# A change to a kernel

A Trainium2 kernel in Tile. Each change is traced through the code before it is run; then its result is given, and at the end why.

## The inputs

From the reference program:

~~~python
D_MODEL = 1024
BATCH = 1
SEQ = 2048
DEPTH = 1
GRID_W = 64
CTX_LEN = 256
D_MIX = D_MODEL
EPS = 1e-6
A_GROUPS = 4
A_WIDTH = D_MIX // 2
A_GROUP_DIM = A_WIDTH // A_GROUPS
CHUNK_A = 128
ROWS_PER_CHUNK = CHUNK_A // GRID_W
B_HEADS = 4
B_WIDTH = D_MIX - A_WIDTH
B_DV = B_WIDTH // B_HEADS
B_DK = B_DV // 2
B_KEY_WIDTH = B_HEADS * B_DK
GATE_RANK = 16
GATE_TAU = 16.0
CHUNK_B = 64
N_GROUPS = 8
EXPERTS_PER_GROUP = 8
N_EXPERTS = N_GROUPS * EXPERTS_PER_GROUP
TOP_K = 2
D_EXPERT = D_MODEL // 2
MOE_BLOCK = 128
OFF_AU = 0
OFF_AV = OFF_AU + A_WIDTH
OFF_BQ = OFF_AV + A_WIDTH
OFF_BR = OFF_BQ + B_KEY_WIDTH
OFF_BK = OFF_BR + B_WIDTH
OFF_BV = OFF_BK + B_KEY_WIDTH
OFF_BG = OFF_BV + B_WIDTH
D_IN = OFF_BG + 2 * GATE_RANK
kernel_name = 'hymba_gmlp_gla_hmoe_dit'
_drawn_inputs = setup_inputs
def setup_inputs(seed: int = 0) -> dict:
    key = jax.random.key(seed)
    ks = jax.random.split(key, 32)
    L, D = DEPTH, D_MODEL
    nrm = lambda k, shape, s: jax.random.normal(k, shape, jnp.float32) * s
    return {
        'x': nrm(ks[0], (BATCH, SEQ, D), 1.0),
        'c': nrm(ks[1], (BATCH, D), 1.0),
        'ctx': nrm(ks[2], (BATCH, CTX_LEN, D), 1.0),
        'c_ctx': nrm(ks[3], (D,), 1.0),
        'w_mod': nrm(ks[4], (L, D, 6 * D), 0.5 * D ** -0.5),
        'b_mod': nrm(ks[5], (L, 6 * D), 0.01),
        'g_norm1': 1.0 + nrm(ks[6], (L, D), 0.01),
        'w_in': nrm(ks[7], (L, D, D_IN), D ** -0.5),
        'ln_v_g': 1.0 + nrm(ks[8], (L, A_WIDTH), 0.01),
        'ln_v_b': nrm(ks[9], (L, A_WIDTH), 0.01),
        'w_sp': nrm(ks[10], (L, A_GROUPS, CHUNK_A, CHUNK_A), CHUNK_A ** -0.5),
        'b_sp': 1.0 + nrm(ks[11], (L, A_GROUPS, CHUNK_A), 0.01),
        'w_gate_up': nrm(ks[12], (L, 2, GATE_RANK, B_KEY_WIDTH), GATE_RANK ** -0.5),
        'b_gate': nrm(ks[13], (L, 2, B_KEY_WIDTH), 0.01),
        'g_gla': 1.0 + nrm(ks[14], (L, B_WIDTH), 0.01),
        'w_out': nrm(ks[15], (L, D_MIX, D), D_MIX ** -0.5),
        'g_norm2': 1.0 + nrm(ks[16], (L, D), 0.01),
        'w_router_g': nrm(ks[17], (L, D, N_GROUPS), D ** -0.5),
        'b_router_g': nrm(ks[18], (L, N_GROUPS), 0.01),
        'w_router_e': nrm(ks[19], (L, D, N_EXPERTS), D ** -0.5),
        'b_router_e': nrm(ks[20], (L, N_EXPERTS), 0.01),
        'w1': nrm(ks[21], (L, N_EXPERTS, D, D_EXPERT), D ** -0.5),
        'w3': nrm(ks[22], (L, N_EXPERTS, D, D_EXPERT), D ** -0.5),
        'w2': nrm(ks[23], (L, N_EXPERTS, D_EXPERT, D), D_EXPERT ** -0.5),
        'g_final': 1.0 + nrm(ks[24], (D,), 0.01),
    }
def setup_inputs(seed=0):
    import zlib
    import numpy as np
    out = dict(_drawn_inputs(seed))
    spreads = {}
    factors = {'ctx': 6.405,
     'c_ctx': 8.0,
     'b_mod': 4.192,
     'g_norm1': 8.0,
     'ln_v_g': 8.0,
     'ln_v_b': 8.0,
     'b_sp': 8.0,
     'b_gate': 8.0,
     'g_gla': 8.0,
     'g_norm2': 8.0,
     'b_router_g': 8.0,
     'b_router_e': 25.258,
     'g_final': 31.505}
    for name, (base, spread) in spreads.items():
        noise = np.random.default_rng([zlib.crc32(name.encode()), seed]).standard_normal(out[name].shape)
        drawn = base * np.exp(spread * noise) if base else spread * noise
        out[name] = __import__('jax').numpy.asarray(drawn.astype(out[name].dtype))
    for name, factor in factors.items():
        out[name] = (out[name] * factor).astype(out[name].dtype)
    return out
~~~

## The kernel

This version passes the check below. Parts that the changes do not touch are left out, as marked.

~~~python
from contextlib import ExitStack
from itertools import islice, zip_longest
import concourse.bass as bass
import concourse.tile as tile
from concourse import mybir
from concourse._compat import with_exitstack
F32 = mybir.dt.float32
F32R = mybir.dt.float32r
BF = mybir.dt.bfloat16
I32 = mybir.dt.int32
U32 = mybir.dt.uint32
AF = mybir.ActivationFunctionType
OP = mybir.AluOpType
AX = mybir.AxisListType
P = 128
S, D, LC = 2048, 1024, 256
KD = D // P
NT, NCT = S // P, LC // P
NP, NCP = NT // 2, NCT // 2
H, DK, DV, CB = 4, 64, 128, 64
G, NE, EG, F = 8, 64, 8, 512
KF = F // P
EPS = 1e-6
RS_C = 2.0 ** -65.56
@with_exitstack
def kernel_body(ctx: ExitStack, tc: tile.TileContext, a: dict, out: bass.AP):
    nc = tc.nc
    vec, act, pool, pe, sp = nc.vector, nc.scalar, nc.gpsimd, nc.tensor, nc.sync
    ctx.enter_context(tc.manual_schedule())
    const = ctx.enter_context(tc.tile_pool(name="const", bufs=1))
    dram = ctx.enter_context(tc.tile_pool(name="dram", bufs=1, space=bass.MemoryType.DRAM))
    ps1 = ExitStack()
    psp = ps1.enter_context(tc.tile_pool(name="ps", bufs=1, space=bass.MemoryType.PSUM))
    wa = ctx.enter_context(tc.tile_pool(name="wa", bufs=14))
    wb = ctx.enter_context(tc.tile_pool(name="wb", bufs=16))
    p1s = ExitStack()
    p1k = p1s.enter_context(tc.tile_pool(name="p1k", bufs=1))
    p1x = p1s.enter_context(tc.tile_pool(name="p1x", bufs=4))
    NB = {"tp": 2, "mm": 4, "aux": 2}
    def pt(tag, shape, name):
        return psp.tile(list(shape), F32, name=name, tag=tag, bufs=NB[tag])
    def dt(name, shape):
        return dram.tile(list(shape), F32, name=name)
# ... lines 44 to 52 left out
    def rsqrt(sm, dst, src, scale, n):
        x = sm.tile([P, n], F32, name="rs_x", tag=f"rs_x{n}", bufs=2)
        t = sm.tile([P, n], F32, name="rs_t", tag=f"rs_t{n}", bufs=2)
        vec.tensor_scalar(x, src, scale, EPS, op0=OP.mult, op1=OP.add)
        vec.tensor_scalar(t.bitcast(I32), x.bitcast(I32), 1, 0x7FFFFFFF,
                          op0=OP.logical_shift_right, op1=OP.bitwise_xor)
        vec.tensor_scalar(dst, t, RS_C, None, op0=OP.mult)
        for _ in range(3):
            vec.scalar_tensor_tensor(t, dst, -0.5, dst, op0=OP.mult, op1=OP.mult)
            vec.tensor_tensor(t, t, x, op=OP.mult)
            vec.scalar_tensor_tensor(dst, t, 1.5, dst, op0=OP.add, op1=OP.mult)
    def split_w(raw, hi, lo):
        act.activation(hi, raw, AF.Copy)
        vec.tensor_tensor(lo, raw, hi.bitcast(F32), op=OP.subtract)
    def mm3(o, lh, ll, wh, wl, start, stop):
        pe.matmul(o, lh, wh, start=start, stop=False)
        pe.matmul(o, lh, wl, start=False, stop=False)
        pe.matmul(o, ll, wh, start=False, stop=stop)
    def wraw(stg, src, n, per, cols, tag="x", bufs=2):
        out_ = []
        for k0 in range(0, n, per):
            m = min(per, n - k0)
            raw = stg.tile([P, m, cols], F32, name="raw", tag=tag, bufs=bufs)
            sp.dma_start(out=raw, in_=src[:, k0:k0 + m])
            out_.append(raw)
        return out_
    def wsplit1(raw, wp, hs, ls):
        m, cols = raw.shape[1], raw.shape[2]
        hi = wp.tile([P, m, cols], F32R, name="hi", tag="w")
        lo = wp.tile([P, m, cols], F32R, name="lo", tag="w")
        split_w(raw, hi, lo)
        hs += [hi[:, i] for i in range(m)]
        ls += [lo[:, i] for i in range(m)]
    def cload(name, shape, src=None, dt=F32, p=const):
        t = p.tile(list(shape), dt, name=name)
        sp.dma_start(out=t, in_=a[name] if src is None else src)
        return t
    es = ExitStack()
    wk = es.enter_context(tc.tile_pool(name="p1a", bufs=1))
    XT = {}
    def xload(pr):
        isc = pr < 0
        XT[pr] = []
        for t in range(2):
            x = wk.tile([P, D], F32, name="x", tag="x", bufs=2)
            r0 = (2 * (pr + NCP if isc else pr) + t) * P
            sp.dma_start(out=x, in_=(a["ctx"] if isc else a["x"])[r0:r0 + P])
            XT[pr].append(x)
    cs = cload("cs", [P, KD, 2])
    sig = const.tile([P, KD, 2], F32, name="sig")
    act.activation(sig, cs, AF.Silu)
    aT = const.tile([P, KD, 2], F32, name="aT")
    shT = const.tile([P, KD, 2], F32, name="shT")
    mrow = wa.tile([2, 2, 512], F32, name="mrow0", tag="w"), wa.tile([2, 2, 512], F32, name="mrow1", tag="w")
    bmod = wa.tile([2, D], F32, name="bmod0", tag="w"), wa.tile([2, D], F32, name="bmod1", tag="w")
    mtile = [wb.tile([P, D], F32, name="wt", tag="w") for _ in range(2 * KD)]
    for i in range(2 * KD):
        if i == 15:
            raw_kg = wraw(wb, a["w_kg"], KD, 3, 288, "w", 16)
        sp.dma_start(out=mtile[i], in_=a["w_modA"][i // KD, i % KD])
        if i == 6:
            sp.dma_start(out=bmod[0], in_=a["b_mod"][:, 0:D].to_broadcast([2, D]))
        if i == 13:
            xload(-NCP)
    sp.dma_start(out=bmod[1], in_=a["b_mod"][:, D:2 * D].to_broadcast([2, D]))
    g1T = cload("g1T", [P, KD], p=p1k)
    cst = cload("cst", [P, 7 * P])
    ident, tri_f, tri_b, str_f, str_b, low, ones = (cst[:, i * P:(i + 1) * P] for i in range(7))
    raw_v = wraw(wb, a["w_v"], KD, 2, 512, "w", 16)
    trs = wk.tile([P, 4, P], F32R, name="trs")
    pool.tensor_copy(trs.rearrange("p t c -> p (t c)"), cst[:, P:5 * P])
    trir, strr = [trs[:, 0], trs[:, 1]], [trs[:, 2], trs[:, 3]]
    chm = cload("chm", [P, 2], p=p1k)
    wuw = wk.tile([98, H, 2, DK], F32, name="wuw", tag="la")
    pool.memset(wuw, 0.0)
    for d in range(2):
        for i in range(3):
            sp.dma_start(out=wuw[32 * i + 16 * d:32 * i + 16 * d + 16, :, d, :],
                         in_=a["w_gate_up"][d].rearrange("r (h k) -> r h k", h=H))
        sp.dma_start(out=wuw[96:98, :, d, :],
                     in_=a["b_gate"][d:d + 1].rearrange("r (h k) -> r h k", h=H).to_broadcast([2, H, DK]))
    wuw = wuw.rearrange("r h d k -> r (h d k)")
    wup = wk.tile([98, 512], F32R, name="wup")
    wuh = wk.tile([98, 512], F32R, name="wuh", tag="lah")
    isb = wk.tile([98, 2], F32, name="isb")
    pool.memset(isb[:, 0:1], 0.0)
    pool.memset(isb[:, 1:2], 1.0)
    pool.memset(isb[96:97, 0:1], 1.0)
    pool.memset(isb[96:97, 1:2], 0.0)
    dec = p1k.tile([P, 2 * (NT + NCT), H], F32, name="dec")
    qh, ql, rh, rl = [], [], [], []
    kgh, kgl, vh, vl, uh, ul, ah, al = ([] for _ in range(8))
    zgT = [wk.tile([98, P], F32R, name=f"zgT{i}") for i in range(2)]
    for z in zgT:
        vec.memset(z[96:98].bitcast(F32), 1.0)
    sf = [wk.tile([64, 512], F32, name=f"sf{i}") for i in range(2)]
    vec.memset(sf[0], 0.0)
    tt = wk.tile([P, 4, P], F32, name="tt")
    wsp = wk.tile([P, 4, P], F32, name="wsp")
    lng = wk.tile([P, 4], F32, name="lng")
    nsf = 0
    SSQ = {}
    def xsq(pr):
        ss = SSQ[pr] = wk.tile([P, 2], F32, name="ss", tag="ss")
        for t in range(2):
            sq = wk.tile([P, D], BF, name="sq", tag="ke")
            act.activation(sq, XT[pr][t], AF.Square, accum_out=ss[:, t:t + 1])
    def xnorm(pr):
        rs = wk.tile([P, 2], F32, name="rs", tag="rs")
        rsqrt(wk, rs, SSQ[pr], 1.0 / D, 2)
        for t in range(2):
            vec.tensor_scalar(XT[pr][t], XT[pr][t], rs[:, t:t + 1], None, op0=OP.mult)
    XH, XL = {}, {}
    def xhl_new(pr, g):
        for X, n in ((XH, "xh"), (XL, "xl")):
            if g == 0:
                X[pr] = []
            X[pr].append(p1x.tile([P, 2, 256], F32R, name=n, tag=n))
        return XH[pr][-1], XL[pr][-1]
    def xtr(pr, g):
        isc = pr < 0
        xh, xl = xhl_new(pr, g)
        tp = pt("tp", [P, 2, 256], "tp")
        for i in range(2):
            for t in range(2):
                c = 2 * g + i
                pe.transpose(tp[:, i, t * P:(t + 1) * P], XT[pr][t][:, c * P:(c + 1) * P], ident)
        xf = wk.tile([P, 2, 256], F32, name="xf", tag="xf", bufs=2)
        j = 1 if isc else 0
        for i in range(2):
            c = 2 * g + i
            act.activation(xf[:, i], tp[:, i], AF.Identity, bias=shT[:, c, j:j + 1], scale=aT[:, c, j:j + 1])
        vec.tensor_copy(xh, xf)
        vec.tensor_tensor(xl, xf, xh.bitcast(F32), op=OP.subtract)
        if not isc:
            pool.dma_start(out=xD[pr, :, 2 * g:2 * g + 2], in_=xf)
    LHL = {}
    KG, PV, KZ, VV, LA, PB, PR, KDt, KE = ({} for _ in range(9))
    def lhs(pr, t, k):
        ts = slice(t * P, (t + 1) * P)
        return XH[pr][k // 2][:, k % 2, ts], XL[pr][k // 2][:, k % 2, ts]
    def kv_mm(pr, t, k0, k1):
# ... lines 195 to 202 left out
        if k1 == KD:
            kz = KZ[ti] = wk.tile([P, 352], F32, name="kz", tag="kz", bufs=2)
            act.activation(kz[:, 0:288], KG[ti], AF.Copy)
            zh = wk.tile([P, 32], F32R, name="zh", tag="zh")
# ... lines 207 to 209 left out
            VV[ti] = wk.tile([P, 512], F32, name="vv", tag="vv", bufs=2)
# ... lines 211 to 213 left out
    def zg_t(ti):
        pz = pt("tp", [96, P], "pz")
        pe.transpose(pz, KZ[ti][:, 256:352], ident)
        vec.tensor_copy(zgT[ti % 2][0:96], pz)
    def lg_mm(ti):
        lg = pt("aux", [P, 512], "lg")
        pe.matmul(lg, zgT[ti % 2], wup, start=True, stop=True)
        LA[ti] = wk.tile([P, 512], F32, name="la", tag="la")
        e1 = wk.tile([P, 512], F32, name="e1", tag="e1")
        act.activation(e1, lg, AF.Abs)
        act.activation(e1, e1, AF.Exp, scale=-1.0)
        act.activation(e1, e1, AF.Ln, bias=1.0)
        vec.scalar_tensor_tensor(LA[ti], lg, 0.0, e1, op0=OP.min, op1=OP.subtract)
        LHL[ti] = [wk.tile([P, 512], F32R, name=n, tag=n) for n in ("lah", "lal")]
        split_w(LA[ti], *LHL[ti])
    def pb_mm(ti):
# ... lines 230 to 233 left out
        def sums(ps, tri):
            for d in range(2):
                for i in range(2):
                    pe.matmul(ps[:, d], tri[d], lav[i][:, d], start=i == 0, stop=i == 1)
        pr_ = pt("aux", [P, 2, H, DK], "pr_")
        sums(pr_, strr)
        if not isc:
# ... lines 241 to 246 left out
        if not isc:
            en = wk.tile([P, 2, H, DK], F32, name="en", tag="e1")
            act.activation(en, pb, AF.Exp, scale=-1.0)
            KE[ti] = wk.tile([P, H, 2, DK], F32, name="ke", tag="ke")
            for d in range(2):
                vec.tensor_tensor(KE[ti][:, :, d], kk, en[:, d], op=OP.mult)
        er = wk.tile([P, 2, H, DK], F32, name="er", tag="er")
        act.activation(er, pr_, AF.Exp)
        KDt[ti] = wk.tile([P, H, 2, DK], F32, name="kd", tag="kd")
        for d in range(2):
            vec.tensor_tensor(KDt[ti][:, :, d], kk, er[:, d], op=OP.mult)
        if not isc:
            eb = wk.tile([P, 512], F32, name="eb", tag="lal")
# ... lines 260 to 262 left out
    def pk_tr(ti):
        pk = pt("tp", [P, 512], "pk")
        for h in range(H):
            pe.transpose(pk[:, h * P:(h + 1) * P], KE[ti][:, h].rearrange("p d k -> p (d k)"), ident)
        kt = wk.tile([P, 512], F32, name="kt", tag="er")
        vec.tensor_copy(kt, pk)
        pool.dma_start(out=kveD[ti, :, 0:512], in_=kt)
    def pkv_mm(ti):
        nonlocal nsf
        ci = 2 * (ti + NCT)
        pkvs = [pt("aux", [P, 512], "pkv") for _ in range(2)]
        for h in range(H):
            hs = slice(h * P, (h + 1) * P)
            for c in range(2):
                cc = slice(64 * c, 64 * c + 64)
                pe.matmul(pkvs[c][:, hs], KDt[ti][cc, h].rearrange("p d k -> p (d k)"), VV[ti][cc, hs],
                          start=True, stop=True)
        for c in range(2):
# ... lines 281 to 285 left out
            kb = wk.tile([P, 512], F32, name="kb", tag="kb", bufs=2)
            act.activation(kb[64:128], pkv[64:128], AF.Copy)
            pool.dma_start(out=kvbD[ci + c], in_=kb[64:128])
            for h in range(H):
                hs = slice(h * P, (h + 1) * P)
                vec.scalar_tensor_tensor(s1[:, hs], s0[:, hs], dec[0:64, ci + c, h:h + 1], pkv[0:64, hs],
                                         op0=OP.mult, op1=OP.add)
    sc = [p1k.tile([P, 512], F32, name=f"sc{i}") for i in range(2)]
    pool.memset(sc[0][64:128], 0.0)
    nsb = 0
    def back(ci, tag="kbb"):
        nonlocal nsb
        s0, s1 = sc[nsb % len(sc)], sc[(nsb + 1) % len(sc)]
        nsb += 1
        kb = wk.tile([P, 512], F32, name="kbb", tag=tag, bufs=2)
        sp.dma_start(out=kb[64:128], in_=kvbD[ci])
        for h in range(H):
            hs = slice(h * P, (h + 1) * P)
            pool.tensor_scalar(s1[64:128, hs], s0[64:128, hs], dec[64:128, ci, h:h + 1], None, op0=OP.mult)
        pool.tensor_tensor(s1[64:128], s1[64:128], kb[64:128], op=OP.add)
    T = NT - 1
    PU, PAV, GU, GA = {}, {}, {}, {}
    def u_mm(pr, cp, i):
        if i == 0:
            PU[pr, cp] = pt("mm", [P, 2, 256], "pu")
        cs_ = slice((2 * cp + i) * P, (2 * cp + i + 1) * P)
        for k in range(KD):
            mm3(PU[pr, cp][:, i], uh[k][:, cs_], ul[k][:, cs_], XH[pr][k // 2][:, k % 2], XL[pr][k // 2][:, k % 2],
                k == 0, k == KD - 1)
    def u_gelu(pr, cp):
        GU[cp] = wk.tile([P, 2, 256], F32, name="gu", tag="gu", bufs=2)
        act.activation(GU[cp], PU[pr, cp], AF.Gelu_apprx_tanh)
    def av_mm(pr, t, k0, k1):
        if k0 == 0:
            PAV[t] = pt("mm", [P, 512], "pav")
        for k in range(k0, k1):
            lh, ll = lhs(pr, t, k)
            mm3(PAV[t], lh, ll, ah[k], al[k], k == 0, k == KD - 1)
    def av_ln(t):
        ga = GA[t] = wk.tile([P, 4, P], F32, name="ga", tag="ga", bufs=2)
        act.activation(ga, PAV[t], AF.Gelu_apprx_tanh)
        st = wk.tile([P, 4, 6], F32, name="st", tag="st")
        mv = wk.tile([P, 4, 2], F32, name="mv", tag="mv")
        for g in range(4):
            vec.bn_stats(st[:, g], ga[:, g])
        for g in range(4):
            vec.bn_aggr(mv[:, g], st[:, g])
        rs = wk.tile([P, 4], F32, name="rs4", tag="rs4")
        rsqrt(wk, rs, mv[:, :, 1], 1.0, 4)
        for g in range(4):
            vec.tensor_scalar(ga[:, g], ga[:, g], mv[:, g, 0:1], rs[:, g:g + 1], op0=OP.subtract, op1=OP.mult)
    def psx_mm(pr, t):
        ti, ga = 2 * pr + t, GA[t]
        ts = slice(t * P, (t + 1) * P)
        psx = pt("aux", [P, 4, P], "psx")
        for g in range(4):
            pe.matmul(psx[:, g], ga[:, g], wsp[:, g], start=True, stop=True)
        if ti < T:
            mf = wk.tile([P, 4, P], F32, name="mf", tag="mf")
        else:
            mf = wb.tile([P, 4, P], F32, name="mf", tag="w")
        for g in range(4):
            vec.scalar_tensor_tensor(mf[:, g], psx[:, g], lng[:, g:g + 1], tt[:, g], op0=OP.mult, op1=OP.add)
        for cp in range(2):
            vec.tensor_tensor(mf[:, 2 * cp:2 * cp + 2], mf[:, 2 * cp:2 * cp + 2], GU[cp][:, :, ts], op=OP.mult)
        (pool if ti < T else act).dma_start(out=mxD[ti, :, 0:4], in_=mf)
    act.preload_act_table_set("natural_log_exp_and_others")
    xsq(-1)
    pm = {}
    for half in range(2):
        for j in range(2):
            pm[j] = pt("mm", [P, 512], "pm")
        for k in range(KD):
            for j in range(2):
                pe.matmul(pm[j][0:2], sig[:, k], mtile[half * KD + k][:, j * 512:(j + 1) * 512],
                          start=k == 0, stop=k == KD - 1)
        for j in range(2):
            vec.tensor_tensor(mrow[half][:, j], pm[j][0:2], bmod[half][:, j * 512:(j + 1) * 512], op=OP.add)
        if half == 0:
            xnorm(-1)
            for i in range(2):
                wsplit1(raw_kg[i], wa, kgh, kgl)
    pmt = pt("aux", [P, 16, 2], "pmt")
    for c in range(16):
        pe.transpose(pmt[:, c], mrow[c // 8][:, (c // 4) % 2, (c % 4) * P:(c % 4 + 1) * P], ident[0:2, 0:2])
    wsplit1(raw_kg[2], wa, kgh, kgl)
    vec.tensor_copy(shT, pmt[:, 0:KD])
    vec.scalar_tensor_tensor(aT, pmt[:, KD:], 1.0, g1T[:, :, None].to_broadcast([P, KD, 2]), op0=OP.add, op1=OP.mult)
    for g in range(4):
        wsplit1(raw_v[g], wa, vh, vl)
        xtr(-1, g)
    pool.tensor_copy(wup[0:64], wuw[0:64])
    pool.tensor_copy(wuh, wuw)
    pool.tensor_tensor(wuw[64:98], wuw[64:98], wuh[64:98].bitcast(F32), op=OP.subtract)
    pool.tensor_scalar(wuw[64:98], wuw[64:98], isb[64:98, 1:2], None, op0=OP.mult)
    vec.scalar_tensor_tensor(wup[64:98], wuh[64:98].bitcast(F32), isb[64:98, 0:1], wuw[64:98], op0=OP.mult, op1=OP.add)
    xload(0)
    raw_ua = []
    def ua_load(i):
        src, k = (a["w_u"], i) if i < KD else (a["w_av"], i - KD)
        raw = wk.tile([P, 512], F32, name="raw", tag="gu" if i % 4 < 2 else "ga", bufs=2)
        sp.dma_start(out=raw, in_=src[:, k])
        raw_ua.append(raw)
    def ua_split(i):
        hs, ls = (uh, ul) if i < 4 else (ah, al)
        hi = wb.tile([P, 2, 512], F32R, name="hi", tag="w")
        lo = wb.tile([P, 2, 512], F32R, name="lo", tag="w")
        for j in range(2):
            split_w(raw_ua[2 * i + j], hi[:, j], lo[:, j])
            hs.append(hi[:, j])
            ls.append(lo[:, j])
    lnb = wk.tile([P, 512], F32, name="lnb", tag="er")
    bsp = wk.tile([1, 512], F32, name="bsp", tag="mf")
    sp.dma_start(out=wsp, in_=a["w_spT"])
    sp.dma_start(out=lng, in_=a["lngT"])
    sp.dma_start(out=lnb, in_=a["ln_v_b"].to_broadcast([P, 512]))
    sp.dma_start(out=bsp, in_=a["b_sp"])
    for i in range(2 * KD):
        ua_load(i)
    t0, t1 = -2, -1
    kv_mm(-1, 0, 0, KD)
    xsq(0)
    zg_t(t0)
    ua_split(0)
    xnorm(0)
    kv_mm(-1, 1, 0, 4)
    lg_mm(t0)
    ua_split(1)
    kv_mm(-1, 1, 4, KD)
    ptt = pt("aux", [P, 4, P], "ptt")
    for g in range(4):
        pe.matmul(ptt[:, g], lnb[:, g * P:(g + 1) * P], wsp[:, g], start=True, stop=False)
# ... lines 418 to 434 left out
    for pr in range(NP):
# ... lines 436 to 462 left out
        else:
            for raw in raw_q:
                wsplit1(raw, wa, qh, ql)
        u_mm(pr, 0, 1)
        lg_mm(t1)
# ... lines 468 to 470 left out
        if not nx:
            for raw in raw_r[0:2]:
                wsplit1(raw, wa, rh, rl)
        u_mm(pr, 1, 1)
        pb_mm(t1)
        if not nx:
            for raw in raw_r[2:4]:
                wsplit1(raw, wa, rh, rl)
        u_gelu(pr, 0)
        u_gelu(pr, 1)
# ... lines 481 to 504 left out
    QP, RP, KVE, SS = {}, {}, {}, {T: [None, None]}
    def c_s0(ti, c):
        SS[ti][c] = sc[nsb % len(sc)]
        sp.dma_start(out=SS[ti][c][0:64], in_=sD[2 * ti + c])
    def c_kv(ti):
        if ti == T:
            KVE[ti] = [wb.tile([P, 512], F32, name=f"kve{i}", tag="w") for i in range(3)]
        else:
            KVE[ti] = [wk.tile([P, 512], F32, name=f"kve{i}", tag=f"kve{i}", bufs=2) for i in range(3)]
        for i in (2, 0, 1):
            sp.dma_start(out=KVE[ti][i], in_=kveD[ti, :, i * 512:(i + 1) * 512])
    def q_mm(ti):
        QP[ti] = pt("mm", [P, 256], "pq")
        for k in range(KD):
            mm3(QP[ti], *lhs(ti // 2, ti % 2, k), qh[k], ql[k], k == 0, k == KD - 1)
    def r_mm(ti, k0, k1):
        if k0 == 0:
            RP[ti] = pt("mm", [P, 512], "prr")
        for k in range(k0, k1):
            mm3(RP[ti], *lhs(ti // 2, ti % 2, k), rh[k], rl[k], k == 0, k == KD - 1)
# ... lines 525 to 540 left out
    W, WT = {}, []
    NW, NR = 25, 28
    def wload(n, eng=sp):
        for m in range(len(W), min(n, len(seq))):
            if m < NR:
                WT.append((wa if m < 14 else wb if m < NW else wk).tile([P, D], F32, name=f"we{m}", tag="w" if m < NW else f"we{m}"))
            e, k = seq[m]
            W[e, k] = WT[m % NR]
            eng.dma_start(out=W[e, k], in_=a["w_e"][e, :, k * D:(k + 1) * D])
    es = ExitStack()
    wk = es.enter_context(tc.tile_pool(name="p1c", bufs=1))
    atf = wk.tile([P, H, P], F32, name="atf")
    atb = wk.tile([P, H, P], F32, name="atb")
    pool.memset(atf, 0.0)
    pool.memset(atb, 0.0)
    sc += [wk.tile([P, 512], F32, name=f"sc{i}") for i in range(2, 5)]
    nsb = 1
    back(2 * (T + NCT))
    QE, QT, AT, SR, PO, BO, XF = ({} for _ in range(7))
    def c_x(pr):
        XF[pr] = []
        for i in range(2):
            xf = wk.tile([P, 4, 256], F32, name="xfc", tag="x", bufs=2)
            sp.dma_start(out=xf, in_=xD[pr, :, 4 * i:4 * i + 4])
            XF[pr].append(xf)
    def c_split(pr, g):
        split_w(XF[pr][g // 2][:, 2 * (g % 2):2 * (g % 2) + 2], *xhl_new(pr, g))
    def c_st(ti):
        SS[ti] = [None, None]
        for c in (1, 0):
            c_s0(ti, c)
            if 2 * ti + c:
                back(2 * (ti + NCT) + c)
    def c_q(ti):
        pq = QP[ti]
        qe = QE[ti] = wk.tile([P, H, 2, DK], F32, name="qe", tag="qe")
        ebv = KVE[ti][2].rearrange("p (d h k) -> p d h k", d=2, h=H)
        for d in range(2):
            vec.scalar_tensor_tensor(qe[:, :, d], pq.rearrange("p (h k) -> p h k", h=H), DK ** -0.5, ebv[:, d],
                                     op0=OP.mult, op1=OP.mult)
    def c_r(ti):
        SR[ti] = wk.tile([P, 512], F32, name="sr", tag="sr", bufs=2)
        act.activation(SR[ti], RP[ti], AF.Silu)
    def c_qt(ti):
        pqt = pt("tp", [P, H, P], "pqt")
        for h in range(H):
            pe.transpose(pqt[:, h], QE[ti][:, h].rearrange("p d k -> p (d k)"), ident)
        QT[ti] = wk.tile([P, H, P], F32, name="qt", tag="qt", bufs=2)
        act.activation(QT[ti], pqt, AF.Copy)
    def c_att(ti):
        kt = KVE[ti][0].rearrange("p (h j) -> p h j", h=H)
        qt = QT[ti]
        paf = pt("aux", [P, H, P], "paf")
        pab = pt("aux", [P, H, P], "pab")
        for h in range(H):
            pe.matmul(paf[:, h], kt[0:64, h], qt[0:64, h], start=True, stop=True)
            pe.matmul(pab[:, h], kt[64:128, h], qt[64:128, h], start=True, stop=True)
        vec.copy_predicated(atf, msk[:, 0:1].to_broadcast([P, H, P]), paf)
        vec.copy_predicated(atb, msk[:, 1:2].to_broadcast([P, H, P]), pab)
        AT[ti] = wk.tile([P, H, P], F32, name="at", tag="at")
        vec.tensor_tensor(AT[ti], atf, atb, op=OP.add)
    def c_o(ti):
        po = PO[ti] = pt("aux", [P, H, P], "po")
        qt = QT[ti]
        for h in range(H):
            hs = slice(h * P, (h + 1) * P)
            pe.matmul(po[:, h], AT[ti][:, h], KVE[ti][1][:, hs], start=True, stop=False, skip_group_check=True)
            for c in range(2):
                pe.matmul(po[64 * c:64 * c + 64, h], qt[:, h, 64 * c:64 * c + 64], SS[ti][c][:, hs],
                          start=False, stop=True, skip_group_check=True)
        ss = wk.tile([P, H], F32, name="ss4", tag="ss4")
        jk = wk.tile([P, H, P], BF, name="jk", tag="jk")
        for h in range(H):
            act.activation(jk[:, h], po[:, h], AF.Square, accum_out=ss[:, h:h + 1])
        rs = wk.tile([P, H], F32, name="rs4c", tag="rs4c")
        rsqrt(wk, rs, ss, 1.0 / DV, H)
        bo = BO[ti] = wk.tile([P, H, P], F32, name="bo", tag="bo")
# ... lines 618 to 620 left out
    def c_bt(ti):
        pbt = pt("tp", [P, H, P], "pbt")
        for h in range(H):
            pe.transpose(pbt[:, h], BO[ti][:, h], ident)
        if ti:
            mf = wk.tile([P, H, P], F32, name="mfc", tag="mfc")
        else:
            mf = wa.tile([P, H, P], F32, name="mfc", tag="w")
        for h in range(H):
            act.activation(mf[:, h], pbt[:, h], AF.Copy, scale=ggl[:, h:h + 1])
        act.dma_start(out=mxD[ti, :, 4:8], in_=mf)
    MW, RO = {}, {}
    def mod2_load(i, pl=wb):
        for k in range(2 * i, 2 * i + 2):
            wt = MW[k // KD, k % KD] = pl.tile([P, D], F32, name="wt2", tag="w")
            sp.dma_start(out=wt, in_=a["w_modB"][k // KD, k % KD])
    macc = None
    g1b = wk.tile([P, D], F32, name="g1b")
    def mod2(i):
        nonlocal macc
        grp, k0 = i // 4, (i % 4) * 2
        if k0 == 0:
            macc = wk.tile([P, D], F32, name="macc", tag="macc") if grp < 3 else wa.tile([P, D], F32, name="macc", tag="w")
            vec.memset(macc, 0.0)
            sp.dma_start(out=macc[0:1], in_=a["b_mod"][:, (2 + grp) * D:(3 + grp) * D])
        for k in range(k0, k0 + 2):
            wt = MW.pop((grp, k))
            vec.scalar_tensor_tensor(macc, wt, sig[:, k, 0:1], macc, op0=OP.mult, op1=OP.add)
    def mod2_mm(i):
        grp, k0 = i // 4, (i % 4) * 2
        if k0 == 6:
            bct = g1b if grp == 0 else wa.tile([P, D], F32, name="bct", tag="w")
            if grp == 2:
                gn2 = wb.tile([P, D], F32, name="gn2", tag="w")
                sp.dma_start(out=gn2, in_=a["g_norm2"].to_broadcast([P, D]))
            for j in range(2):
                c = slice(j * 512, (j + 1) * 512)
                pm = pt("mm", [P, 512], "pm2")
                pe.matmul(pm, ones, macc[:, c], start=True, stop=True)
                if grp == 2:
                    vec.scalar_tensor_tensor(bct[:, c], pm, 1.0, gn2[:, c], op0=OP.add, op1=OP.mult)
                else:
                    vec.tensor_copy(bct[:, c], pm)
            if grp:
                pool.dma_start(out=bcD[grp:grp + 1], in_=bct[0:1])
    oh_, ol_ = [], []
    def wo_load(k):
        RO[k] = wa.tile([P, D], F32, name="rawo", tag="w")
        sp.dma_start(out=RO[k], in_=a["w_o"][:, k])
        pool.tensor_tensor(RO[k], RO[k], g1b, op=OP.mult)
    def wo(k):
        raw = RO.pop(k)
        hi = wb.tile([P, D], F32R, name="hi", tag="w")
        lo = wb.tile([P, D], F32R, name="lo", tag="w")
        split_w(raw, hi, lo)
        oh_.append(hi)
        ol_.append(lo)
    MX, MF, MFD, XR, PM = {}, [], {}, {}, {}
    def warm(o, n):
        for _ in range(n):
            pe.matmul(o, ident, cst[:, 0:512], start=True, stop=True)
    def d_x(ti, pl=None, tag="xd"):
        x = XR[ti] = (pl or wk).tile([P, D], F32, name="xd", tag=tag, **({} if pl else {"bufs": 2}))
        sp.dma_start(out=x, in_=a["x"][ti * P:(ti + 1) * P])
    def d_mm(ti, j, k0=0, k1=KD):
        mh, ml = MX[ti]
        c = slice(j * 512, (j + 1) * 512)
        if k0 == 0:
            PM[ti, j] = pt("mm", [P, 512], "pmx")
        pm = PM[ti, j]
        for k in range(k0, k1):
            mm3(pm, mh[:, k], ml[:, k], oh_[k][:, c], ol_[k][:, c], k == 0, k == KD - 1)
    NQ = 12
    ggl = cload("gglT", [P, H], p=wk)
# ... lines 695 to 704 left out
    for it in range(NT):
# ... lines 706 to 733 left out
        if it == NT - 2:
            for i in range(2):
                MX[T - i] = [wa.tile([P, KD, P], F32R, name=f"mx{j}", tag="w") for j in range(2)]
                split_w(MF[i], *MX[T - i])
                d_x(T - i, wa, "w")
            MFD[T - 2] = wa.tile([P, KD, P], F32, name="mfd", tag="w")
            sp.dma_start(out=MFD[T - 2], in_=mxD[T - 2])
# ... lines 741 to 753 left out
        if it == NT - 3:
            for i in range(2):
                mf = wk.tile([P, KD, P], F32, name="mfd", tag="x", bufs=2)
# ... lines 757 to 762 left out
    coh = const.tile([P, NE], F32R, name="coh")
    cohf = coh.bitcast(F32)
    vec.tensor_scalar(coh, cst[:, 0:NE], 0.0, None, op0=OP.mult)
    zero = const.tile([P, 1], F32, name="zero")
    vec.memset(zero, 0.0)
    es = ExitStack()
    wk = es.enter_context(tc.tile_pool(name="p1d", bufs=1))
    lor = wk.tile([P, 2, P], F32R, name="lor")
    vec.tensor_copy(lor.rearrange("p t c -> p (t c)"), cst[:, 5 * P:7 * P])
    lowr, onesr = lor[:, 0], lor[:, 1]
    bc = [wk.tile([P, D], F32, name=f"bc{i}") for i in range(2)]
    wr = wk.tile([P, KD, G + NE], F32, name="wr")
    br = wk.tile([P, G + NE], F32, name="br")
    iota = wk.tile([P, NE], F32, name="iota")
    HH, HN, HT = ({} for _ in range(3))
    def d_load(ti):
        mf = MFD[ti] = wk.tile([P, KD, P], F32, name="mfd", tag="x", bufs=2)
        sp.dma_start(out=mf, in_=mxD[ti])
    def d_split(ti):
        mf = MFD.pop(ti)
        mh = wk.tile([P, KD, P], F32R, name="mhd", tag="mhd", bufs=2)
        ml = wk.tile([P, KD, P], F32R, name="mld", tag="mld", bufs=2)
        split_w(mf, mh, ml)
        MX[ti] = mh, ml
    for i in range(2):
        sp.dma_start(out=bc[i], in_=bcD[1 + i:2 + i].to_broadcast([P, D]))
    sh2b, a2b = bc
    pos = wk.tile([P, 2 * P], F32, name="pos")
    pool.iota(pos, pattern=[[1, 2 * P]], base=0, channel_multiplier=0, allow_small_or_imprecise_dtypes=True)
    tok1 = wk.tile([P, NT], F32, name="tok1")
    pool.iota(tok1, pattern=[[P, NT]], base=1, channel_multiplier=1, allow_small_or_imprecise_dtypes=True)
    off = wk.tile([P, 1], F32, name="off")
    vec.tensor_scalar(off, tok1[:, 0:1], float(S), None, op0=OP.add)
    sp.dma_start(out=wr, in_=a["w_r72"])
    sh2T = wk.tile([P, KD], F32, name="sh2T")
    br2 = wk.tile([P, G + NE], F32, name="br2")
    sp.dma_start(out=iota, in_=a["iota"])
    sp.dma_start(out=br, in_=a["b_r72"].to_broadcast([P, G + NE]))
    ti_f = wk.tile([P, 512, 2], F32, name="ti_f", tag="ht")
    pool.iota(ti_f[:, :, 0].rearrange("p (a b) -> p a b", b=P), pattern=[[0, 4], [1, P]], base=S,
# ... lines 803 to 807 left out
    tok = wk.tile([P, NT], F32, name="tok")
    pool.iota(tok, pattern=[[P, NT]], base=0, channel_multiplier=1, allow_small_or_imprecise_dtypes=True)
    def d_mix(ti, j):
        if j == 0:
            HH[ti] = wk.tile([P, D], F32, name="hd", tag="hd", bufs=2)
        c = slice(j * 512, (j + 1) * 512)
        if (ti, j) not in PM:
            d_mm(ti, j)
        vec.tensor_tensor(HH[ti][:, c], PM[ti, j], XR[ti][:, c], op=OP.add)
    def d_norm(ti, between=()):
        h = HH[ti]
        pool.dma_start(out=accD[ti * P:(ti + 1) * P], in_=h)
        ss = wk.tile([P, 1], F32, name="ssd", tag="ssd")
        hn = HN[ti] = wk.tile([P, D], F32, name="hn", tag="hn")
# ... lines 822 to 827 left out
        rs = wk.tile([P, 1], F32, name="rsd", tag="rsd")
        rsqrt(wk, rs, ss, 1.0 / D, 1)
        vec.scalar_tensor_tensor(hn, h, rs, a2b, op0=OP.mult, op1=OP.mult)
        vec.tensor_tensor(hn, hn, sh2b, op=OP.add)
        pool.dma_start(out=hnD[ti * P:(ti + 1) * P], in_=hn)
    def d_norm0(ss):
        rs = wk.tile([P, 1], F32, name="rsd", tag="rsd")
        rsqrt(wk, rs, ss, 1.0 / D, 1)
        act.activation(XR[0], HN[0], AF.Copy, scale=rs)
        pool.dma_start(out=hnD[0:P], in_=XR[0], accum_op=OP.add)
        return rs
    def d_tr(ti):
        ht = HT[ti] = wk.tile([P, KD, P], F32, name="ht", tag="ht")
        for q in range(2):
            tp = pt("tp", [P, 4, P], "tpd")
            for i in range(4):
                c = 4 * q + i
                pe.transpose(tp[:, i], HN[ti][:, c * P:(c + 1) * P], ident)
            act.activation(ht[:, 4 * q:4 * q + 4], tp, AF.Copy)
    RT = {}
    sm = lambda n, w=1, dt=F32: wk.tile([P, w], dt, name=n, tag=n, bufs=2)
    PL = {}
    def d_logit(ti):
        pl = PL[ti] = pt("aux", [P, G + NE], "pl")
        for k in range(KD):
            pe.matmul(pl, HT[ti][:, k], wr[:, k], start=k == 0, stop=k == KD - 1)
    def g_route(ti, rs=None):
        L = wk.tile([P, G + NE], F32, name="L", tag="L", bufs=2)
        if rs is None:
            vec.tensor_tensor(L, PL[ti], br, op=OP.add)
            yield
        else:
            vec.scalar_tensor_tensor(L, PL[ti], rs, br2, op0=OP.mult, op1=OP.add)
            yield
        gm, gi, gif = sm("gm", 8), sm("gi", 8, U32), sm("gif")
# ... lines 863 to 869 left out
        og, mk = sm("og", 8), wk.tile([P, G, EG], F32, name="mk", tag="mk", bufs=2)
# ... lines 871 to 875 left out
        vec.tensor_tensor(mk, L[:, 8:72].rearrange("p (g e) -> p g e", g=G),
                          og[:, :, None].to_broadcast([P, G, EG]), op=OP.mult)
        yield
        le = sm("le", 8)
        vec.tensor_reduce(le, mk.rearrange("p g e -> p e g"), axis=AX.X, op=OP.add)
        yield
        m1, i1, f = sm("m1", 8), sm("i1", 8, U32), sm("f", 2)
# ... lines 883 to 890 left out
        yield
        vec.scalar_tensor_tensor(le2, o1, -3.0e38, le, op0=OP.mult, op1=OP.add)
        yield
        m2, i2 = sm("m2", 8), sm("i2", 8, U32)
# ... lines 895 to 903 left out
        act.activation(e2, df, AF.Exp)
        vec.scalar_tensor_tensor(ef, gif.to_broadcast([P, 2]), 8.0, f, op0=OP.mult, op1=OP.add)
        yield
        oh = wk.tile([P, 2, NE], F32, name="oh", tag="oh", bufs=2)
        vec.tensor_tensor(oh, iota[:, None, :].to_broadcast([P, 2, NE]), ef[:, :, None].to_broadcast([P, 2, NE]),
                          op=OP.is_equal)
        yield
        ot = wk.tile([P, NE], F32R, name="ot", tag="ot", bufs=2)
        vec.tensor_tensor(ot, oh[:, 0], oh[:, 1], op=OP.add)
        yield
        RT[ti] = e2, se, ot, oh, ef
    def g_rank(ti, *more_):
        e2, se, ot, oh, ef = RT[ti]
        dn = sm("dn")
        prk = pt("aux", [P, NE], "prk")
        pe.matmul(prk, lowr, ot, start=True, stop=False)
        for m in more_:
            pe.matmul(prk, onesr, m, start=False, stop=False)
        pe.matmul(prk, onesr, coh, start=False, stop=True)
        pair = const.tile([P, 2, 2], F32, name="pair", tag="pair", bufs=3)
        pool.tensor_copy(pair[:, :, 0], tok[:, ti:ti + 1].to_broadcast([P, 2]))
        what = wk.tile([P, 2, 3, NE], F32R, name="what", tag="what", bufs=2)
        act.activation(what[:, :, 0], oh, AF.Copy, scale=tok1[:, ti:ti + 1])
        vec.scalar_tensor_tensor(dn, e2, 1.0, se, op0=OP.add, op1=OP.mult)
        yield
        vec.reciprocal(pair[:, 0, 1:2], dn)
# ... lines 930 to 932 left out
        gh, gl = wk.tile([P, 2], F32R, name="gh", tag="gh", bufs=2), sm("gl", 2)
# ... lines 934 to 939 left out
        rk, at = sm("rk", 2), wk.tile([P, 2, 2 * P], F32R, name="at", tag="at", bufs=2)
        ri = const.tile([P, 2], I32, name="ri", tag="ri", bufs=3)
        prod = wk.tile([P, 2, NE], F32, name="prod", tag="prod", bufs=2)
        vec.tensor_tensor(prod, oh, prk[:, None, :].to_broadcast([P, 2, NE]), op=OP.mult)
        yield
        vec.tensor_tensor(coh, cohf, ot.bitcast(F32), op=OP.add)
        yield
        vec.tensor_reduce(rk, prod, axis=AX.X, op=OP.add)
        yield
        for i in range(2):
            vec.tensor_scalar(at[:, i], pos, rk[:, i:i + 1], None, op0=OP.is_equal)
            yield
        vec.scalar_tensor_tensor(ri, ef, float(S), rk, op0=OP.mult, op1=OP.add)
        yield
        SC[ti], TB[ti] = (ri, pair), (at, what)
    def lanes(*gs):
        for _ in zip_longest(*gs):
            pass
    def d_route(ti, n):
        g = g_route(ti)
        lanes(islice(g, n))
        return g
    def d_rank(ti):
        lanes(g_rank(ti))
    def d_tab(ti):
        at, what = TB[ti]
        for i in range(2):
            for b in range(2):
                pe.matmul(slots[:, b].rearrange("p i e -> p (i e)"), at[:, i, b * P:(b + 1) * P],
                          what[:, i].rearrange("p i e -> p (i e)"), start=False,
                          stop=ti == 0 and i == 1 and b == 1, skip_group_check=True)
    def d_scat(ti, half=range(2)):
        ri, pair = SC[ti]
        for i in half:
            pool.indirect_dma_start(out=tabD, out_offset=bass.IndirectOffsetOnAxis(ap=ri[:, i:i + 1], axis=0),
                                    in_=pair[:, i], in_offset=None)
    SC, TB = {}, {}
    TRK = 5
    for it in range(NT):
# ... lines 979 to 986 left out
        if it < 4:
            mod2_load(NQ + it, wa)
        if 4 <= it < 11:
            wload(2 * (it - 3))
# ... lines 991 to 1020 left out
        if it == 2:
            HT[-1] = wa.tile([P, KD, P], F32, name="ht", tag="w")
            pool.tensor_copy(HT[-1], sh2T[:, :, None].to_broadcast([P, KD, P]))
        if it == 3:
            d_logit(-1)
            vec.tensor_tensor(br2, PL[-1], br, op=OP.add)
        if 1 <= it < 5:
            mod2(NQ + it - 1)
# ... lines 1029 to 1031 left out
    xgr = [wb.tile([P, D], F32R, name=f"xg{i}", tag="w") for i in range(3)]
    xqr = [wb.tile([P, D], F32R, name="xq0", tag="w")]
    y2 = wb.tile([P, D], F32, name="y2", tag="w")
# ... lines 1035 to 1037 left out
    for x in xgr + xqr:
        act.activation(x, zero.to_broadcast([P, D]), AF.Copy)
    wm = pt("tp", [P, 512], "wm")
    warm(wm, 5)
# ... lines 1042 to 1048 left out
    idx = const.tile([P, NB2], I32, name="idx")
    gate = const.tile([P, NB2], F32, name="gate")
    none = wk.tile([P, 2, NE], F32, name="none")
    vec.tensor_scalar(none, slots[:, :, 0], 0.0, off, op0=OP.is_equal, op1=OP.mult)
    vec.scalar_tensor_tensor(idx.rearrange("p (b e) -> p b e", b=2), slots[:, :, 0], -1.0, none, op0=OP.add, op1=OP.add)
    ghi = wk.tile([P, 2, NE], F32, name="ghi")
    vec.tensor_copy(ghi, slots[:, :, 1])
    vec.tensor_tensor(gate.rearrange("p (b e) -> p b e", b=2), ghi, slots[:, :, 2], op=OP.add)
    es.close()
    nblk = const.tile([1, NE], I32, name="nblk")
    ps1.close()
    es = ExitStack()
    psp = es.enter_context(tc.tile_pool(name="pse", bufs=1, space=bass.MemoryType.PSUM))
    wk = es.enter_context(tc.tile_pool(name="moe", bufs=1))
    g2b = wk.tile([P, D], F32, name="g2b")
    col = lambda t, e: t[:, e:e + 1]
    def gath(x, ix):
        pool.indirect_dma_start(out=x, out_offset=None, in_=hnD,
                                in_offset=bass.IndirectOffsetOnAxis(ap=ix, axis=0),
                                bounds_check=S - 1, oob_is_err=False)
    xqr.append(wk.tile([P, D], F32R, name="xq1"))
# ... lines 1070 to 1073 left out
    wload(NR, pool)
    pool.dma_start(out=g2b, in_=bcD[3:4].to_broadcast([P, D]))
    PA, TP, PY, TH = ([psp.tile([P, 512], F32, name=f"{n}{i}") for i in range(2)] for n in ("pa", "tpe", "py", "th"))
    four = lambda t: t.rearrange("p (c n) -> p c n", c=4)
    pc = TH[1][:, 0:NE]
    pe.matmul(pc, ones, cohf, start=True, stop=True)
    ci_ = wk.tile([1, NE], I32, name="ci_")
    warm(PA[1], 3)
    vec.tensor_scalar(ci_, pc[0:1], float(P - 1), None, op0=OP.add)
    vec.tensor_scalar(nblk, ci_, 7, None, op0=OP.logical_shift_right)
    most = wk.tile([1, 1], I32, name="most")
    vec.tensor_reduce(most, nblk, axis=mybir.AxisListType.X, op=OP.max)
    BOUND = "a count of at most S rows over blocks of P"
    xhl = [wk.tile([P, KD, P], F32R, name=n) for n in ("xhe", "xle")]
    hx = [wk.tile([P, KF, P], F32R, name=n) for n in ("hhe", "hle")]
    hx2 = [wk.tile([P, KF, P], F32R, name=n) for n in ("hh2", "hl2")]
    hf = tri_f
    sh = wk.tile([P, F], F32, name="she")
    sh2 = [wk.tile([P, F], F32, name=f"sh2{i}") for i in range(2)]
    y1 = wk.tile([P, D], F32, name="y1")
    Y = [y1, wk.tile([P, D], F32, name="y0")]
    def xprep(x, hl, tp):
        xh, xl = hl
        for c in range(KD):
            pe.transpose(four(tp[c // 4])[:, c % 4], x[:, c * P:(c + 1) * P], ident)
        for q in range(2):
            qs = slice(4 * q, 4 * q + 4)
            act.activation(xh[:, qs], four(tp[q]), AF.Copy)
            vec.tensor_tensor(xl[:, qs], four(tp[q]), xh[:, qs].bitcast(F32), op=OP.subtract)
    def htr(sh, th):
        for i in range(KF):
            pe.transpose(four(th)[:, i], sh[:, i * P:(i + 1) * P], ident)
    def hsplit(th, hx):
        hh, hl = hx
        act.activation(hh, four(th), AF.Copy)
        if th is TH[0]:
            act.activation(hf, four(th)[:, KF - 1], AF.Copy)
        vec.tensor_tensor(hl, four(th), hh.bitcast(F32), op=OP.subtract)
    def glu(pa, sh):
        act.activation(sh, pa[0], AF.Silu)
        vec.tensor_tensor(sh, sh, pa[1], op=OP.mult)
    def yevac(py, gt, y):
        for i in range(2):
            c = slice(i * 512, (i + 1) * 512)
            vec.scalar_tensor_tensor(y[:, c], py[i], gt, g2b[:, c], op0=OP.mult, op1=OP.mult)
    def scat(y, ix):
        pool.indirect_dma_start(out=accD, out_offset=bass.IndirectOffsetOnAxis(ap=ix, axis=0),
                                in_=y, in_offset=None, bounds_check=S - 1, oob_is_err=False,
                                compute_op=OP.add)
    R, LAG = 8, 3
    LA = R - LAG - 1
    ring = [[wk.tile([P, 512], F32R, name=f"{n}{i}") for n in ("wh", "wl")] for i in range(R)]
# ... lines 1126 to 1128 left out
    def need(p, raw=None):
        nonlocal nsp
        while nsp <= min(p, len(hseq) - 1):
            e, k, i = hseq[nsp]
            if nsp != raw:
                split_w(W[e, k][:, i * 512:(i + 1) * 512], *ring[nsp % R])
            nsp += 1
    def both(two, one):
        nonlocal nsp
        n0 = nsp
        two()
        n1, nsp = nsp, n0
        yield
        one()
        assert nsp == n1
    def mms(o, hl, k, i, nk, ring_):
        mm3(o, hl[0][:, k], hl[1][:, k], *ring_, k == 0, k == nk - 1)
    def rows2(e):
        return [t.rearrange("p (k n) -> p k n", k=KD) for t in (xgr[e % 3], xqr[e % 2])]
    def block(base, n, outs, hls, at, raw=None):
# ... lines 1149 to 1160 left out
    def more(e):
        n = nc.values_load(nblk[0:1, e:e + 1], engines=[mybir.EngineType.Pool], min_val=0, max_val=S // P,
                           skip_runtime_bounds_check_because=BOUND)
        with tc.If(n > 1, preferred_fallthrough_block=False):
            gath(xq[e % 2], col(idx, NE + e))
    NB_ = {}
    def count(e):
        return nc.values_load(nblk[0:1, e:e + 1], min_val=0, max_val=S // P, skip_runtime_bounds_check_because=BOUND)
    def again(e, ks, outs, hl):
        wh, wl = ring[nsp % R]
        raw = y2[:, F:]
        for k in range(ks[0], ks[1]):
            for i in range(2):
                pool.dma_start(out=raw, in_=a["w_e"][e, :, k * D + i * 512:k * D + (i + 1) * 512])
                split_w(raw, wh, wl)
                mms(outs[i], hl, k - ks[0], i, ks[1] - ks[0], (wh, wl))
    def rest():
        x, hl = xq[0], rows2(0)
        n = nc.values_load(most, min_val=0, max_val=S // P, skip_runtime_bounds_check_because=BOUND)
        with tc.If(n > 2, preferred_fallthrough_block=False):
            for e in range(NE):
                n = count(e)
                with tc.If(n > 2, preferred_fallthrough_block=False):
                    with tc.For_i(2, n, 1) as i:
                        tb2 = wk.tile([P, 2], F32, name="tb2")
                        pool.dma_start(out=tb2, in_=tabD[bass.ds(i * P + e * S, P)])
                        ix2 = wk.tile([P, 1], I32, name="ix2")
# ... lines 1188 to 1198 left out
        at = {4: lambda: hsplit(TH[0], hx)} if e else {}
        base = hpos[e, 0, 0]
        def two():
            xprep(xq[e % 2], rows2(e), TP)
            block(base, 2 * KD, (PA, TP), (xhl, rows2(e)), at)
            glu(PA, sh)
            glu(TP, sh2[e % 2])
        def one():
            block(base, 2 * KD, (PA,), (xhl,), at)
            glu(PA, sh)
# ... lines 1209 to 1215 left out
        at = {}
# ... lines 1217 to 1220 left out
        def two():
            htr(sh2[e % 2], TH[1])
            hsplit(TH[1], hx2)
            block(base, 2 * KF, (PY, PA), (hx, hx2), at)
            yevac(PA, col(gate, NE + e), y2)
            scat(y2, col(idx, NE + e))
        def one():
            block(base, 2 * KF, (PY,), (hx,), at, base + 2 * KF - 1)
# ... lines 1229 to 1264 left out
    with tc.tile_pool(name="fin", bufs=1) as wk:
        gf = wk.tile([P, D], F32, name="gf")
        hf = [wk.tile([P, D], F32, name=f"hf{i}") for i in range(NT)]
        for h, ti in zip(hf, range(NT)):
            sp.dma_start(out=h, in_=accD[ti * P:(ti + 1) * P])
            if ti == 1:
                sp.dma_start(out=gf, in_=a["g_final"].to_broadcast([P, D]))
        for g in range(0, NT, 2):
            ss = wk.tile([P, 2], F32, name="ssf", tag="ssf", bufs=2)
            for i in range(2):
                sq = wk.tile([P, D], BF, name="sqf", tag="sqf")
                act.activation(sq, hf[g + i], AF.Square, accum_out=ss[:, i:i + 1])
            rs = wk.tile([P, 2], F32, name="rsf", tag="rsf", bufs=2)
# ... lines 1278 to 1282 left out
def _layout(inp):
    import numpy as np
    A = {k: np.asarray(v) for k, v in inp.items()}
# ... lines 1286 to 1291 left out
    z["w_modA"], z["w_modB"] = wm[0:2], wm[2:6]
    z["b_mod"] = A["b_mod"].reshape(1, 6 * D)
    z["g1T"] = A["g_norm1"][0].reshape(KD, P).T
    w = kmaj(A["w_in"][0])
    z["w_u"], z["w_av"], z["w_q"], z["w_r"] = w[:, :, 0:512], w[:, :, 512:1024], w[:, :, 1024:1280], w[:, :, 1280:1792]
# ... lines 1297 to 1314 left out
    same = j // CB == i // CB
# ... lines 1316 to 1321 left out
    z["iota"] = np.tile(np.arange(NE, dtype=np.float32), (P, 1))
    return {k: np.ascontiguousarray(v) for k, v in z.items()}
def kernel(**inputs):
# ... lines 1325 to 1331 left out
    for name, v in z.items():
        arrays[f"in_{name}_dram"] = v
        aps[name] = nc.dram_tensor(f"in_{name}_dram", v.shape, mybir.dt.from_np(v.dtype), kind="ExternalInput").ap()
    out = nc.dram_tensor("out_0_dram", (S, D), F32, kind="ExternalOutput").ap()
# ... lines 1336 to 1340 left out
~~~

## The check

Each version is built for the chip and then run in the instruction-level simulator with its race detector on. The run must end, and the outputs must be finite and agree with the reference within bounds. A version can fail by a data race, a semaphore race, a deadlock, NaN or inf, wrong values, a read of memory that it has not written, or a refusal by the build. The simulator fills memory that was never written with NaN and refuses most reads of bytes that still belong to an earlier tile. Tile gives a tile its slot at its first write; tiles of one tag take their slots in the order in which the code first writes them, while other ready work may be reordered; a deadlock over slots is found when the kernel is built.

## Change 1, to the kernel above

~~~diff
--- before.py
+++ after.py
@@ -103,18 +103,23 @@
     act.activation(sig, cs, AF.Silu)
     aT = const.tile([P, KD, 2], F32, name="aT")
     shT = const.tile([P, KD, 2], F32, name="shT")
-    mrow = wa.tile([2, 2, 512], F32, name="mrow0", tag="w"), wa.tile([2, 2, 512], F32, name="mrow1", tag="w")
-    bmod = wa.tile([2, D], F32, name="bmod0", tag="w"), wa.tile([2, D], F32, name="bmod1", tag="w")
+    J = [slice(32 * j, 32 * j + 2) for j in range(2)]
+    mrow = [wa.tile([34, 512], F32, name=f"mrow{i}", tag="w") for i in range(2)]
+    bmod = [wa.tile([34, 512], F32, name=f"bmod{i}", tag="w") for i in range(2)]
+    def bmod_load(i):
+        for j in range(2):
+            c = i * D + j * 512
+            sp.dma_start(out=bmod[i][J[j]], in_=a["b_mod"][:, c:c + 512].to_broadcast([2, 512]))
     mtile = [wb.tile([P, D], F32, name="wt", tag="w") for _ in range(2 * KD)]
     for i in range(2 * KD):
         if i == 15:
             raw_kg = wraw(wb, a["w_kg"], KD, 3, 288, "w", 16)
         sp.dma_start(out=mtile[i], in_=a["w_modA"][i // KD, i % KD])
         if i == 6:
-            sp.dma_start(out=bmod[0], in_=a["b_mod"][:, 0:D].to_broadcast([2, D]))
+            bmod_load(0)
         if i == 13:
             xload(-NCP)
-    sp.dma_start(out=bmod[1], in_=a["b_mod"][:, D:2 * D].to_broadcast([2, D]))
+    bmod_load(1)
     g1T = cload("g1T", [P, KD], p=p1k)
     cst = cload("cst", [P, 7 * P])
     ident, tri_f, tri_b, str_f, str_b, low, ones = (cst[:, i * P:(i + 1) * P] for i in range(7))
@@ -357,17 +362,18 @@
             pm[j] = pt("mm", [P, 512], "pm")
         for k in range(KD):
             for j in range(2):
-                pe.matmul(pm[j][0:2], sig[:, k], mtile[half * KD + k][:, j * 512:(j + 1) * 512],
+                pe.matmul(pm[j][J[j]], sig[:, k], mtile[half * KD + k][:, j * 512:(j + 1) * 512],
                           start=k == 0, stop=k == KD - 1)
         for j in range(2):
-            vec.tensor_tensor(mrow[half][:, j], pm[j][0:2], bmod[half][:, j * 512:(j + 1) * 512], op=OP.add)
+            vec.tensor_tensor(mrow[half][J[j]], pm[j][J[j]], bmod[half][J[j]], op=OP.add)
         if half == 0:
             xnorm(-1)
             for i in range(2):
                 wsplit1(raw_kg[i], wa, kgh, kgl)
     pmt = pt("aux", [P, 16, 2], "pmt")
     for c in range(16):
-        pe.transpose(pmt[:, c], mrow[c // 8][:, (c // 4) % 2, (c % 4) * P:(c % 4 + 1) * P], ident[0:2, 0:2])
+        j = J[(c // 4) % 2]
+        pe.transpose(pmt[:, c], mrow[c // 8][j, (c % 4) * P:(c % 4 + 1) * P], ident[j, j])
     wsplit1(raw_kg[2], wa, kgh, kgl)
     vec.tensor_copy(shT, pmt[:, 0:KD])
     vec.scalar_tensor_tensor(aT, pmt[:, KD:], 1.0, g1T[:, :, None].to_broadcast([P, KD, 2]), op0=OP.add, op1=OP.mult)
~~~

### Trace

1. Hunks, in order.
- Hunk 1a: adds `J = [0:2, 32:34]`. `mrow` and `bmod` go from two partitions by 1024 fp32 to `[34, 512]` fp32, pool `wa`, tag "w", two tiles each as before.
- Hunk 1b: `bmod_load(i)` replaces one DMA per `bmod[i]` with two on the `sp` queue, into partitions 0:2 and 32:34.
- Hunk 2a: the matmul output moves from `pm[j][0:2]` to `pm[j][J[j]]`, PSUM tag "mm".
- Hunk 2b: the VectorE add reads and writes at partitions `J[j]`.
- Hunk 2c: the 16 transposes into `pmt` (tag "aux") read `mrow[c // 8][j, ...]` and `ident[j, j]`.

2. Slots in `wa`. The new tiles take 512 × 4 = 2048 bytes per partition, against 4096 before. The tag is sized to its largest tile, and `[P, D]` fp32 tiles of 4096 bytes share it, so the slot size stays. First writes in code order: bmod0, bmod1, mrow0, kg hi/lo twice, mrow1, as before. The count against `bufs=14` has not moved, so no new wait for a slot arises.

3. `bmod_load`. With `c = i * D + j * 512`: (0,0) gives 0:512, (0,1) 512:1024, (1,0) 1024:1536, (1,1) 1536:2048. Together these are the old `0:D` and `D:2 * D`, well inside 6144 columns. Destination `bmod[i][J[j]]` is `[2, 512]`, matching `to_broadcast([2, 512])`. Do the two DMAs of one tile collide? Their partitions are disjoint, and each names every destination element once. Dtype is fp32 on both sides, so no cast is asked of `sp`. Their queue neighbours, the `mtile` loads and `cload("g1T")`, touch other tiles.

4. Unwritten rows. Partitions 2 to 31 of `bmod` and `mrow` are never written and hold NaN. Is any of them read? `bmod` appears only as `bmod[i][J[j]]` and `bmod[half][J[j]]`; `mrow` as `mrow[half][J[j]]` and `mrow[c // 8][j, ...]`. Every printed read lies in 0:2 or 32:34, rows that the DMA or the add wrote under the same name.

5. The matmuls. `sig[:, k]` is `[128, 2]`, the moving operand `[128, 512]`, the output `[2, 512]` fp32, one 2 KiB bank. For j = 1 the output starts at PSUM partition 32. The Trainium skill, "TensorE: Matmul & The Clock Gate", says the column tile comes from the output's start partition, at 0, 32, 64 or 96, so 32 is legal. Both operands start at partition 0, one row tile for all.
Accumulation: k = 0 has `start=True` for each j, k = 1 to 7 add, k = 7 stops. Can one group's start clear the other's bits? `pm[0]` and `pm[1]` are separate live `[P, 512]` tiles, so separate banks; half 0 and half 1 use the four "mm" slots. They now also sit in different quadrants. Each group clears only its own bank.

6. The add. For j = 1: output `mrow[half][32:34]`, inputs `pm[1][32:34]` in PSUM and `bmod[half][32:34]` in SBUF. One PSUM input only, one SBUF input only, all starting at partition 32, all `[2, 512]`. Values: `pm[j]` holds columns `j*512` onward of `mtile[half*KD + k]`, and the bias is column `half*D + j*512` onward. They agree. Tile orders the read after the last matmul and the DMA through its tracked dependencies.

7. Transpose indices. c = 0: `mrow[0][0:2, 0:128]`. c = 3: `mrow[0][0:2, 384:512]`. c = 4: `mrow[0][32:34, 0:128]`, old chunk j = 1. c = 8: `mrow[1][0:2, 0:128]`. c = 15: `mrow[1][32:34, 384:512]`. The mapping to `pmt[:, c]` equals the old one. `ident[32:34, 32:34]` is a diagonal block of `cst[:, 0:128]`; the values of `cst` are built in left-out lines of `_layout`, but `ident` serves as the 128 × 128 identity in `xtr`, so that block is the 2 × 2 identity. Data and identity both start at partition 32, a legal row position, and the output starts at partition 0. Rebinding `j` to a slice harms nothing printed: `xtr`, `ua_split` and `bmod_load` bind their own `j`.

8. The bank of `pmt`. The tile is `[P, 16, 2]` fp32, 128 bytes per partition, one bank, and each transpose writes all 128 partitions, so all four quadrants. The contraction size is 2. Before the change all 16 operands started at partition 0, one row tile. Now the row tile runs: c = 0 to 3 at row 0, c = 4 to 7 at row 32, c = 8 to 11 at row 0, c = 12 to 15 at row 32. Are writes from different row tiles into this bank kept apart?
The Trainium skill, "PSUM — Partial Sum Buffer", says different row tiles may not access the same bank at once, that software must synchronise them, and that such writes raised the collision error at four or more columns and gave silently wrong sums at one or two. The TensorE page cited in step 5 says matmuls start and end in program order, yet those in distinct row groups run concurrently, a few ns apart. Program order therefore does not separate c = 3 from c = 4.

9. What could stand between them? The loop issues the 16 transposes back to back with no other instruction. Tile serialises same-bank pairs of two different engines; two TensorE instructions get queue order only, which does not cover different row tiles. c = 3 writes columns 6:8 and c = 4 columns 8:10, disjoint bytes. Input waits: c = 0 waits for the add into `mrow[0][0:2]`, c = 4 for the add into `mrow[0][32:34]`; such a wait is on VectorE, not on completion of c = 3, and those adds precede the half 1 matmuls in the code. At 7→8 and 11→12 too the wait is on VectorE, not on completion of the transpose before. The passing code gives separate tiles to row tiles elsewhere: `paf`/`pab`, and `pkvs[c]` for `cc` = 0:64 and 64:128. Here no such split exists, and three row-tile switches share one bank with nothing ordering them.

10. Remaining places. `vec.tensor_copy(shT, pmt[:, 0:KD])` and the `aT` instruction are unchanged, read PSUM from VectorE, and Tile orders them after the TensorE writes of that bank. No block with waits was removed. Space does not grow.

11. Weighing. Steps 2 to 7 close: shapes, indices, slots, accumulation groups and partition starts are sound. The one fault is the bank conflict in `pmt`, first met at c = 3 → c = 4, present on every schedule because the pair is adjacent in the TensorE queue with no completion wait. A refusal by the builder of this same pattern is possible but rests on nothing printed, and wrong `shT` values would come only after the conflict. The forecast is a PSUM bank conflict reported as a data race.

Verdict before the run: it fails with a data race (chance of passing: 27 in 100).

### Result

The version failed with a data race.

~~~text
PsumBankConflict: PSUM bank conflict (core 0): PE WRITE(pmt_263) and the earlier PE WRITE(pmt_263) both use PSUM bank 4, partitions 0-31, and nothing orders them: the earlier instruction is PE instruction #36 and engine PE is only synchronized with PE instructions through #16. PSUM collision: two Tensor Engine matmuls from different row tiles (stationary operands at SBUF partitions 0 and 32, tiling mode 32x128) write the same PSUM bank quadrant (partitions 0-127 and 0-127) without ordering. The PE array runs different row tiles of one tiling mode concurrently; on trn2 this is NRT error 1004 (PSUM_COLLISION) at 4 or more fp32 columns per matmul and silently wrong sums at 1-2 columns.
Prior Instruction I-267 :  PE Matmult out=[dt.float32@pmt_263_set+6:[[32, 128], [1, 2]]] in=[dt.float32@cst_147_set:[[896, 2], [1, 2]], dt.float32@mrow0_95_set+384:[[512, 2], [1, 128]]] start_tensor_calc=True stop_tensor_calc=True is_transpose=True tile_size=(32, 128) tile_position=(0, 0) 
Current Instruction I-268 :  PE Matmult wait:S[DVE_49]>=5 out=[dt.float32@pmt_263_set+8:[[32, 128], [1, 2]]] in=[dt.float32@cst_147_set+28704:[[896, 2], [1, 2]], dt.float32@mrow0_95_set+16384:[[512, 2], [1, 128]]] start_tensor_calc=True stop_tensor_calc=True is_transpose=True tile_size=(32, 128) tile_position=(32, 0) 
~~~

## Trying a fix

Steps 8 and 9 found it. PE instruction #36, I-267, reads `mrow0` at partition 0 (c = 3); I-268 at 32 (c = 4). Both write `pmt_263`, bank 4; I-268 waits only on `DVE_49`. Each row tile needs its own bank, which keeps the move to `J[j]`.

~~~diff
--- before.py
+++ after.py
@@ -371,11 +371,14 @@
             for i in range(2):
                 wsplit1(raw_kg[i], wa, kgh, kgl)
-    pmt = pt("aux", [P, 16, 2], "pmt")
+    pmt = [pt("aux", [P, 8, 2], f"pmt{j}") for j in range(2)]
     for c in range(16):
-        j = J[(c // 4) % 2]
-        pe.transpose(pmt[:, c], mrow[c // 8][j, (c % 4) * P:(c % 4 + 1) * P], ident[j, j])
+        j = (c // 4) % 2
+        pe.transpose(pmt[j][:, 4 * (c // 8) + c % 4], mrow[c // 8][J[j], (c % 4) * P:(c % 4 + 1) * P], ident[J[j], J[j]])
     wsplit1(raw_kg[2], wa, kgh, kgl)
-    vec.tensor_copy(shT, pmt[:, 0:KD])
-    vec.scalar_tensor_tensor(aT, pmt[:, KD:], 1.0, g1T[:, :, None].to_broadcast([P, KD, 2]), op0=OP.add, op1=OP.mult)
+    for j in range(2):
+        q = slice(4 * j, 4 * j + 4)
+        vec.tensor_copy(shT[:, q], pmt[j][:, 0:4])
+        vec.scalar_tensor_tensor(aT[:, q], pmt[j][:, 4:8], 1.0, g1T[:, q, None].to_broadcast([P, 4, 2]),
+                                 op0=OP.add, op1=OP.mult)
     for g in range(4):
         wsplit1(raw_v[g], wa, vh, vl)
~~~

Each `pmt[j]` is a live tile with its own bank and takes writes from one row tile only, so queue order suffices inside it. The two tiles fill both "aux" slots; the next printed user, `lg`, waits for VectorE reads issued earlier in the code, so no deadlock is expected. Columns 4j to 4j+3 of `shT` and `aT` match the old chunks. A later fault hidden by the first one is the remaining risk. Chance of passing: 88 in 100.

The patched version passed the check.

The run confirms that the build and the race detector accept two tiles; the patched version was not run on a chip. The patch cures the fault and keeps the move to `J[j]`. It takes the second "aux" slot, so `lg`, the next printed user of the tag, now waits for a release (the left-out lines of `kv_mm` before it are not seen), though its operand `zgT` already descends from `shT` and `aT` through `xtr`. The two reads become four. No other printed place needs mending.

## Why change 1 failed

The rule is in the Trainium skill, "PSUM — Partial Sum Buffer": different row tiles may not access one bank at once, and software must separate them. Before the change every transpose read partitions 0:2 with `ident[0:2, 0:2]`, one row tile, so queue order sufficed.

A chip would be at risk too: the page reports silently wrong sums at one or two columns, and these writes have two (not run).

The trace in hindsight. Step 8 found the two row tiles sharing the bank of `pmt`; step 9 decided it by naming c = 3 and c = 4 as the first pair and by ruling out a wait of one on the other. The run settles the doubt in step 11: the builder did not refuse the pattern. The switches 7→8 and 11→12 were not reached (not run). Step 7 inferred the identity block without the left-out `_layout` lines; the patched version keeps `ident[J[j], J[j]]` and agrees with the reference.

To carry over. When a change moves matmul or transpose operands to another start partition such as 32, list the row tile of each TensorE write per PSUM tile. Writes from different row tiles of one tiling mode into the same PSUM bank quadrant need separate tiles, a completion wait or an explicit drain, even at disjoint columns.
